# A change to a kernel

A Trainium2 kernel in raw Bass. Each change is traced through the code before it is run; then its result is given, and at the end why.

## The inputs

From the reference program:

~~~python
D_MODEL = 2048
BATCH = 1
SEQ = 256
DEPTH = 1
DEC_BATCH = 8
DEC_SEQ = 8
PAST_LEN = 256
PAGE_SIZE = 128
HEAD_DIM = 128
N_HEADS = D_MODEL // HEAD_DIM
N_ATT_HEADS = N_HEADS // 2
N_GDN_HEADS = N_HEADS - N_ATT_HEADS
W_ATT = N_ATT_HEADS * HEAD_DIM
W_GDN = N_GDN_HEADS * HEAD_DIM
D_IN = 3 * W_ATT + 4 * W_GDN + 2 * N_GDN_HEADS
MOBA_BLOCK = 256
MOBA_TOP_K = 3
Q_CHUNK = 16
GDN_CONV = 4
GDN_CHUNK = 64
D_FF = 256 * ((8 * D_MODEL // 3 + 255) // 256)
FFN_CONV = 3
NUM_BUCKETS = 32
MAX_DISTANCE = 128
EPS = 1e-6
NEG = -1e30
kernel_name = 'hymba_gdn_moba_convffn_step'
_drawn_inputs = setup_inputs
def setup_inputs(seed: int = 0) -> dict:
    key = jax.random.key(seed)
    ks = jax.random.split(key, 24)
    f32 = jnp.float32
    n_pages = PAST_LEN // PAGE_SIZE
    n_pool = (5 * DEC_BATCH * n_pages + 3) // 4
    def nrm(k, shape, s):
        return jax.random.normal(k, shape, f32) * s
    page_table = jax.random.permutation(ks[4], n_pool)[:DEC_BATCH * n_pages].reshape(DEC_BATCH, n_pages).astype(jnp.int32)
    dt = jnp.exp(jax.random.uniform(ks[12], (DEPTH, N_GDN_HEADS), f32, math.log(1e-3), math.log(1e-1)))
    return {
        'x_prompt': nrm(ks[0], (BATCH, SEQ, D_MODEL), 1.0),
        'x_sample': nrm(ks[1], (DEC_BATCH, DEC_SEQ, D_MODEL), 1.0),
        'cache_k': nrm(ks[2], (DEPTH, n_pool, PAGE_SIZE, N_ATT_HEADS, HEAD_DIM), 1.0),
        'cache_v': nrm(ks[3], (DEPTH, n_pool, PAGE_SIZE, N_ATT_HEADS, HEAD_DIM), 1.0),
        'page_table': page_table,
        'state_gdn': nrm(ks[5], (DEPTH, DEC_BATCH, N_GDN_HEADS, HEAD_DIM, HEAD_DIM), 0.1),
        'state_gdn_conv': nrm(ks[6], (DEPTH, DEC_BATCH, GDN_CONV - 1, 3 * W_GDN), 1.0),
        'state_ffn_conv': nrm(ks[7], (DEPTH, DEC_BATCH, FFN_CONV - 1, 2 * D_FF), 1.0),
        'rms_mix_w': 1.0 + nrm(ks[8], (DEPTH, D_MODEL), 0.02),
        'w_in': nrm(ks[9], (DEPTH, D_MODEL, D_IN), D_MODEL ** -0.5),
        'gdn_conv_w': nrm(ks[10], (DEPTH, GDN_CONV, 3 * W_GDN), GDN_CONV ** -0.5),
        'gdn_a_log': jnp.log(jax.random.uniform(ks[11], (DEPTH, N_GDN_HEADS), f32, 1.0, 16.0)),
        'gdn_dt_bias': dt + jnp.log(-jnp.expm1(-dt)),
        'gdn_norm_w': 1.0 + nrm(ks[13], (DEPTH, HEAD_DIM), 0.02),
        'w_out': nrm(ks[14], (DEPTH, D_MODEL, D_MODEL), D_MODEL ** -0.5),
        'rms_ffn_w': 1.0 + nrm(ks[15], (DEPTH, D_MODEL), 0.02),
        'w_up': nrm(ks[16], (DEPTH, D_MODEL, 2 * D_FF), D_MODEL ** -0.5),
        'ffn_conv_w': nrm(ks[17], (DEPTH, FFN_CONV, 2 * D_FF), FFN_CONV ** -0.5),
        'ffn_conv_b': nrm(ks[18], (DEPTH, 2 * D_FF), 0.02),
        'w_down': nrm(ks[19], (DEPTH, D_FF, D_MODEL), D_FF ** -0.5),
        'rel_bias': nrm(ks[20], (NUM_BUCKETS, N_ATT_HEADS), 0.5),
        'final_norm_w': 1.0 + nrm(ks[21], (D_MODEL,), 0.02),
    }
def setup_inputs(seed=0):
    import zlib
    import numpy as np
    out = dict(_drawn_inputs(seed))
    spreads = {}
    factors = {'gdn_norm_w': 6.364, 'rms_ffn_w': 2.745, 'ffn_conv_b': 4.121, 'final_norm_w': 2.765}
    for name, (base, spread) in spreads.items():
        noise = np.random.default_rng([zlib.crc32(name.encode()), seed]).standard_normal(out[name].shape)
        drawn = base * np.exp(spread * noise) if base else spread * noise
        out[name] = jnp.asarray(drawn.astype(out[name].dtype))
    for name, factor in factors.items():
        out[name] = (out[name] * factor).astype(out[name].dtype)
    return out
~~~

## The kernel

This version passes the check below. Parts that the changes do not touch are left out, as marked.

~~~python
import math
import numpy as np
import concourse.bass as bass
from concourse import mybir
F32 = mybir.dt.float32
F32R = mybir.dt.float32r
I32 = mybir.dt.int32
ACT = mybir.ActivationFunctionType
ALU = mybir.AluOpType
AX = mybir.AxisListType
P = 128
DM = 2048
KT = DM // P
SEQ, DB, DT = 256, 8, 8
NS = DB * DT
TOK = SEQ + NS
# ... lines 17 to 21 left out
NBK = 32
NEG = -1e30
EPS = 1e-6
SCALE = P ** -0.5
CQ = 4
CC = 256
RING = 4
BLK = 32
LEVELS = [1, 2, 4, 8, 16]
CONST_COLS = {}
def constants():
    i = np.arange(P)
    c, r = i[None, :], i[:, None]
    parts = {
        "ident": c == r,
        "ones": np.ones((P, P)),
        "upto": r <= c,
        "upto8": (r <= c) & (r // DT == c // DT),
        "same8": r // DT == c // DT,
        "negP": np.where(r <= c, 0.0, NEG),
        "neg8": np.where((r <= c) & (r // DT == c // DT), 0.0, NEG),
        "causal": np.where(c <= r, 0.0, NEG),
        "batch": (r // DT == np.arange(DB)[None, :]),
        "batch4": (r // DT % 4 == np.arange(4)[None, :]),
    }
    own = r % 32 // DT == np.arange(4)[None, :]
    parts["pick"] = np.broadcast_to(np.arange(33)[None, :] == 1, (P, 33))
# ... lines 49 to 54 stand in the diff
    parts["identB"] = cb == rb
    parts["blocks"] = c // BLK == r // BLK
    for s in LEVELS:
        parts[f"lev{s}"] = (rb // (2 * s) == cb // (2 * s)) & (rb // s != cb // s) & (rb < cb)
    m = np.arange(3 * P)
    n = np.maximum(2 * P - 1 - m, 0)
    nf = np.maximum(n, 1).astype(np.float32)
    half = NBK // 2
    large = half + (np.log(nf / np.float32(half)) / np.float32(math.log(128 / half)) * half).astype(np.int32)
    bucket = np.where(n < half, n, np.minimum(large, NBK - 1))
    parts["bucket"] = np.concatenate([bucket[None, :] == np.arange(NBK)[:, None], np.zeros((P - NBK, 3 * P))], 0)
    at = 0
    for k, v in parts.items():
        CONST_COLS[k] = (at, v.shape[1])
        at += v.shape[1]
    return np.concatenate([np.asarray(v, np.float32) for v in parts.values()], 1)
CONSTS = constants()
# ... lines 72 to 80 left out
    for name, pairs, per in PHASES:
# ... lines 82 to 111 left out
ROOT_AT = 6
# ... lines 113 to 122 left out
def gdn_steps(g):
# ... lines 124 to 157 left out
    for j in range(2):
        s += [("P", "us", g, j)] + ([("V", "um", g, 1)] if j == 0 else [])
        for h in (2 * j, 2 * j + 1):
            s += (tail[:1] if h == 1 else []) + [("V", "us", g, h), ("G", "so", g, h)]
    if g:
        s += [("P", "gs"), ("A", "gs"), ("G", "gs")]
# ... lines 164 to 166 left out
def att_steps(g):
    s = [("G", "pk", g, 0), ("G", "pk", g, 1)]
    s = s + [("G", "hk", g)] if g else [("G", "hk", g)] + s
    s += [("V", "hk", g), ("P", "hb", g), ("V", "hb", g)]
    for t in range(3):
        s += [("P", "kv", g, t), ("A", "kv", g, t), ("G", "kv", g, t)]
    s += [("G", "pv", g, 2), ("G", "pv", g, 0), ("G", "pv", g, 1), ("G", "pv", g, 3)]
    s += [("P", "S", g, 0), ("V", "S", g, 0), ("A", "E", g, 0)]
    for h in range(4):
        if h < 3:
# ... lines 177 to 201 stand in the diff
def ffn_param_steps():
    s = []
    for r in range(5):
        s += [("P", "fp", r), ("A", "fp", r)]
    return s
# ... lines 207 to 217 stand in the diff
PACE = {"P": 0.85, "A": 1, "V": 1, "G": 1}
SPREAD = {"delta": 1.4, "attention": 1.25}
PARTS = 4
LO_LATER = 8
EARLY_A = ("hk", "hb", "pk", "pv", "kv")
def gdn_first(x, start):
    if x[1] in ("qs", "nr"):
# ... lines 225 to 231 left out
def schedule():
# ... lines 233 to 242 left out
    chain = [(x, ROOT_AT + 1) for x in scalar_steps()]
# ... lines 244 to 252 left out
    order = [x for x, _ in chain]
# ... lines 254 to 256 left out
    at, i = 0, 0
# ... lines 258 to 295 left out
    n, at = {}, {}
# ... lines 297 to 318 left out
def heads(ap, n):
    return ap[:, 0:4 * n].rearrange("p (h n) -> p h n", h=4)
def build(nc, I, O):
# ... lines 322 to 326 left out
        def put(self, name, shape, dt=F32):
            size = 4 * int(np.prod(shape[1:]))
            t = nc.alloc_sbuf_tensor_at(name, shape, dt, offset=self.at)
            self.at += -(-size // 64) * 64
            assert self.at <= top, (name, self.at - top)
            return t
# ... lines 333 to 340 left out
    cst = sp_.put("consts", [P, CONSTS.shape[1]])
    small = sp_.put("small", [P, 704])
# ... lines 343 to 347 left out
    reg = [m.put(f"reg{g}", [P, 12, TOK]) for g in range(2)]
    zz_at = m.at
    zz = m.put("z_gate", [P, 8, TOK])
    work_at = m.at
# ... lines 352 to 370 left out
    S = m.put("state", [P, 4, P])
# ... lines 372 to 390 left out
    ssm2 = nc.alloc_sbuf_tensor_at("state_s2", [P, DB, P], F32, offset=xx_at)
    upto_hi = [nc.alloc_sbuf_tensor_at(f"upto_g_hi{i}", [P, 4, P], F32R, offset=o) for i, o in ((0, dec0_at), (1, setat))]
    upto_lo = [nc.alloc_sbuf_tensor_at(f"upto_g_lo{i}", [P, 4, P], F32R, offset=o) for i, o in ((0, kb_at), (1, tk_at))]
    umask = nc.alloc_sbuf_tensor_at("u_mask", [P, 4, P], F32, offset=setat + 4 * 2048)
    w = Span(work_at)
# ... lines 396 to 400 left out
    r0.at = mixer_at + 2 * 4 * DM
# ... lines 402 to 404 left out
    abT = r0.put("ab_t", [P, TOK])
    rsb0 = r0.put("rb_rows", [P, 3 * P])
    a = Span(work_at)
    vt = a.put("v_tok", [P, 3, 4, P])
    kst_at = a.at
    pz = a.put("probs_z", [P, 2, 4 * (P + DT)])
# ... lines 411 to 428 stand in the diff
    fnewT = fm.put("ffn_new_t", [P, 2 * FT, 18])
    hf = fm.put("hid", [P, 2, 2, TOK])
    fue = fm.put("ffn_ext", [P, 2, 2, 338])
    sqb = fm.put("squares", [P, 2, 2, TOK])
    rs2 = fm.put("root", [P, TOK])
    assert fm.at <= zz_at
    frow = nc.alloc_sbuf_tensor_at("ffn_rows", [P, 20, P], F32, offset=zz_at)
    zhi = nc.alloc_sbuf_tensor_at("gated_hi", [P, 8, TOK], F32R, offset=mixer_at + 4 * 4 * TOK)
    zlo = nc.alloc_sbuf_tensor_at("gated_lo", [P, 8, TOK], F32R, offset=zz_at)
    fm = Span(work_at)
# ... lines 439 to 442 left out
    yo = nc.alloc_sbuf_tensor_at("y_rows", [P, 3, DM], F32, offset=yo_at)
# ... lines 444 to 447 left out
    psB = nc.alloc_psum_tensor("ps_small", [P, 4, 512], F32)
    b0, b1, b2, b3 = (psB[:, i, :] for i in range(4))
    def C(name, n=P, m_=None):
        at, width = CONST_COLS[name]
        return cst[0:n, at:at + (width if m_ is None else m_)]
    cols = {}
    at = 0
# ... lines 455 to 463 left out
    def diagonal(ap):
        return ap.rearrange("p (j x) -> p j x", j=4)[:, :, 0:P].rearrange("p j (h t) -> p j h t", h=4)[:, :, :, 0:DT]
# ... lines 466 to 485 left out
    done = {"P": sem("pe_step"), "V": sem("dve_step"), "A": sem("act_step"), "G": sem("pool_step")}
    link_sem = {"V": sem("dve_link"), "A": sem("act_link"), "G": sem("pool_link")}
# ... lines 488 to 492 left out
    rb_out, rb_copied, hk_in, kv_out = sem("rb_out"), sem("rb_copied"), sem("hankel_in"), [sem(f"kv_out{i}") for i in range(2)]
    pk_in = [sem(f"k_pages_in{i}") for i in range(2)]
# ... lines 495 to 500 left out
    fin = {k: sem("fin_" + k) for k in ("sq", "sqs", "ss", "ms", "mt", "mr", "r", "w", "t", "ev", "half", "x7", "y0", "y1", "out", "nt", "ne", "no")}
    links = {"V": 0, "A": 0, "G": 0}
    def link(e, E, ins):
        links[E] += 1
        ins.then_inc(link_sem[E], 1)
        e.wait_ge(link_sem[E], links[E])
    def after(e, *key):
        e.wait_ge(done[key[0]], TALLY[key])
# ... lines 509 to 519 left out
        at = 512 * (q if t < 2 else q % 2)
# ... lines 521 to 551 left out
        name, p, q, per = CHUNKS[c]
# ... lines 553 to 561 left out
    with block:
        @block.sync
        def _(sp):
            def load(slot, src, use):
                sp.dma_start(raw[:, slot], src).then_inc(raw_in[slot], 16)
            prompt = I["x_prompt"][0].rearrange("(t p) d -> p t d", p=P)
            sample = I["x_sample"].rearrange("b t d -> (b t) d")
            def x_quarter(q):
                cols_ = slice(512 * q, 512 * q + 512)
                sp.dma_start(xraw[:, 0:2, cols_], prompt[:, :, cols_]).then_inc(x_in[q], 16)
                if q == 0:
                    sp.dma_start(cst[:, 0:P], I["consts"][:, 0:P]).then_inc(ident_in, 16)
                sp.dma_start(xraw[0:NS, 2, cols_], sample[:, cols_]).then_inc(x_in[q], 16)
# ... lines 575 to 582 left out
            sp.dma_start(cst[:, P:], I["consts"][:, P:]).then_inc(consts_in, 16)
# ... lines 584 to 587 left out
            def up_source(i, q):
                pp_, kind, kq = q // 8, (q // 4) % 2, UP_ROWS[q % 4]
                rows = w_up[kq * CQ * P:(kq + 1) * CQ * P, :].rearrange("(k p) n -> p k n", p=P)
# ... lines 591 to 601 left out
            for it in range(NLOOP):
                for t in range(48):
                    half, q = t // 24, t % 24
# ... lines 605 to 623 left out
        def _(act):
            def finish(ins):
                ins.then_inc(done["A"], 1)
            def hi_part(c, slot, use):
                act.wait_ge(raw_in[slot], use * 16 + 16)
                if not isinstance(c, int) or c >= RING:
                    act.wait_ge(mm_done, c - RING + 1)
                act.activation(whi[:, slot], raw[:, slot], ACT.Copy).then_inc(hi_done, 1)
# ... lines 632 to 664 left out
            def step(x):
# ... lines 666 to 743 left out
                elif name == "o":
                    rows = out_rows(k[1])
                    after(act, "P", "os", *k)
                    finish(act.activation(bv[rows].rearrange("p h d -> p (h d)"), b2[rows], ACT.Copy))
                elif name == "oq":
                    rows = out_rows(k[1])
# ... lines 750 to 756 left out
                elif name == "kv":
# ... lines 758 to 764 left out
                    if 3 * g + t >= 2:
                        act.wait_ge(kv_out[t % 2 if g == 0 else (t + 1) % 2], 32 * ((3 * g + t) // 2))
                    if g == 1:
                        act.wait_ge(kv_out[t % 2], 32 * (1 if t == 1 else 2))
                    k_bank, v_bank = (b0, b1) if t == 1 else (b2, b3)
                    act.activation(kst[0:n, (3 * g + t) % 2].rearrange("p h d -> p (h d)"), k_bank[0:n], ACT.Copy)
                    finish(act.activation(vt[0:n, t].rearrange("p h d -> p (h d)"), v_bank[0:n], ACT.Copy))
                elif name == "E":
                    g, h = k
                    after(act, "V", "S", g, h)
                    s_ = sc[:, h % 2]
                    r_ = ast[:, h % 2]
                    act.activation(s_[:, 0:256], s_[:, 0:256], ACT.Exp, bias=r_[:, 0:1], accum_out=r_[:, 2:3])
                    finish(act.activation(s_[:, 256:384], s_[:, 256:384], ACT.Exp, bias=r_[:, 1:2], accum_out=r_[:, 3:4]))
                elif name == "T":
                    g, h = k
                    after(act, "P", "T", g, h)
                    finish(act.activation(pt[:, h % 2], b2[:, 0:384], ACT.Copy))
                elif name == "O":
# ... lines 784 to 792 stand in the diff
                    finish(act.activation(sc[:, q, 0:TOK], sc[:, q, 0:TOK], ACT.Exp, bias=ast[:, q, 0:1], accum_out=ast[:, q, 2:3]))
                elif name == "PT":
# ... lines 795 to 802 stand in the diff
                elif name == "OT":
# ... lines 804 to 814 stand in the diff
                    act.wait_ge(mm_done, FIRST["wg"])
                    after(act, "A", "OT", g, 1)
                    finish(act.activation(xhi[:, 4 * g:4 * g + 4, :], reg[g][:, 0:4, :], ACT.Copy))
                elif name == "fload":
                    act.wait_ge(mm_done, FIRST["wa0"])
                    act.dma_start(frow[0:88, 0:3, :], I["ffn_conv_w"][0].rearrange("m (f c) -> f m c", c=P)).then_inc(fl_in, 16)
                    act.dma_start(frow[0:88, 3, :], I["ffn_conv_b"][0].rearrange("(f c) -> f c", c=P)).then_inc(fl_in, 16)
# ... lines 822 to 824 left out
                elif name == "fp":
                    r = k[0]
                    after(act, "P", "fp", r)
                    finish(act.activation(pF[:, :, 4 * r:4 * r + 4].rearrange("p f j -> p j f"),
                                          psB[:, r % 2, 0:4 * 88].rearrange("p (j f) -> p j f", j=4), ACT.Copy))
# ... lines 830 to 887 left out
            def f_hi(wv, par, pair):
                act.wait_ge(f["h"], wv + 1)
                act.activation(hhi[:, par, 2 * pair:2 * pair + 2, :], hf[:, pair], ACT.Copy).then_inc(f["hhi"], 1)
# ... lines 891 to 902 left out
            for it in range(NLOOP):
                for t in range(48):
                    half, q = t // 24, t % 24
# ... lines 906 to 911 left out
            def new_rows_out(r):
                m_ = min(4, 18 - 4 * r)
                act.wait_ge(fin["nt"], r + 1)
                act.activation(frow[0:88, 4 * r:4 * r + m_, :],
                               psA[0:88, r % 4, 0:m_ * P].rearrange("p (j c) -> p j c", j=m_), ACT.Copy).then_inc(fin["ne"], 1)
# ... lines 917 to 925 left out
            def rows_of_y(q):
                for t in range(3):
                    rows = y_rows(t, q)
                    act.wait_ge(fin["t"], 3 * q + t + 1)
                    act.activation(yo[rows, t, y_cols(t, q)], psA[rows, t, :], ACT.Copy).then_inc(fin["ev"], 1)
# ... lines 931 to 954 left out
            act.activation(yo[:, 1, 0:1024], yo[:, 1, 0:1024], ACT.Copy, scale=root_).then_inc(fin["y1"], 1)
            act.activation(yo[:, 1, 1024:1536], yo[:, 1, 1024:1536], ACT.Copy, scale=root_)
            act.wait_ge(fin["t"], 11)
            act.activation(yo[:, 1, 1536:2048], psA[:, 1, :], ACT.Copy, scale=root_).then_inc(fin["y1"], 1)
        @block.vector
        def _(dve):
            def finish(ins):
                ins.then_inc(done["V"], 1)
            def chain(ins):
                link(dve, "V", ins)
            def tt(out, a_, b_, op):
                return dve.tensor_tensor(out, a_, b_, op)
            def lo_part(c, slot):
                dve.wait_ge(hi_done, c + 1)
                dve.tensor_tensor(wlo[:, slot], raw[:, slot], whi[:, slot].bitcast(F32), ALU.subtract).then_inc(lo_done, 1)
            def evac(n):
                name, p = PAIRS[n]
                bank = 2 * (n % 2)
# ... lines 973 to 980 left out
                if name[0] == "a":
# ... lines 982 to 985 left out
                    tt(reg[g][:, kind * 4 + h:kind * 4 + h + 2, :], two, over_heads(root1, 2), ALU.mult).then_inc(evac_done, 1)
# ... lines 987 to 1012 left out
            def add_pair(m_):
# ... lines 1014 to 1016 left out
                bank = 2 * (n % 2)
                k0 = 2 * out_pair(name, p)
                x = xres[:, k0:k0 + 2, :]
                tt(x, psA[:, bank:bank + 2, 0:TOK], x, ALU.add).then_inc(add_done, 1)
# ... lines 1021 to 1029 left out
            def step(x):
# ... lines 1031 to 1078 left out
                    dve.tensor_copy(sm("ab", P, 0, 32), b1[:, 0:32])
                    chain(dve.tensor_copy(sm("ab", NS, 32, 48), b1[0:NS, 32:48]))
# ... lines 1081 to 1225 left out
                elif name == "oc":
                    g, u = k
                    rows = out_rows(u)
# ... lines 1229 to 1246 left out
                elif name == "o1":
                    u = k[1]
                    rows = out_rows(u)
                    after(dve, "A", "oq", *k)
                    chain(dve.tensor_reduce(of_sample("so", u, 0, 4), pp[rows, :, :], AX.X, ALU.add))
                    finish(dve.scalar_tensor_tensor(out=of_sample("ro", u, 0, 4), in0=of_sample("so", u, 0, 4), scalar=1.0 / P,
                                                    in1=of_sample("eq", u, 4 * u, 4 * u + 4), op0=ALU.mult, op1=ALU.add))
                elif name == "o2":
                    u = k[1]
                    rows = out_rows(u)
# ... lines 1257 to 1273 left out
                elif name == "us":
# ... lines 1275 to 1281 left out
                    bank = h % 2 * 2
# ... lines 1283 to 1298 left out
                elif name == "S":
                    g, h = k
                    after(dve, "P", "S", g, h)
                    s_ = sc[:, h % 2]
                    b_ = psB[:, h % 2, :]
                    if h == 0:
                        after(dve, "V", "hk", g)
                    dve.scalar_tensor_tensor(out=s_[:, 0:256], in0=b_[:, 0:256], scalar=SCALE, in1=bm[:, h, :],
                                             op0=ALU.mult, op1=ALU.add)
                    chain(dve.scalar_tensor_tensor(out=s_[:, 256:384], in0=b_[:, 256:384], scalar=SCALE,
                                                   in1=bm[:, h, P:2 * P], op0=ALU.mult, op1=ALU.add))
                    dve.tensor_reduce(ast[:, h % 2, 0:1], s_[:, 0:256], AX.X, ALU.max, negate=True)
                    finish(dve.tensor_reduce(ast[:, h % 2, 1:2], s_[:, 256:384], AX.X, ALU.max, negate=True))
                elif name == "N":
                    g, h = k
                    s_ = sc[:, h % 2]
                    after(dve, "A", "E", g, h)
                    r_ = ast[:, h % 2]
                    chain(dve.reciprocal(r_[:, 4:6], r_[:, 2:4]))
# ... lines 1318 to 1339 stand in the diff
                elif name == "SN":
                    q = k[1]
                    after(dve, "A", "SE", *k)
                    chain(dve.reciprocal(ast[:, q, 4:5], ast[:, q, 2:3]))
                    finish(dve.tensor_scalar(sc[:, q, 0:TOK], sc[:, q, 0:TOK], ast[:, q, 4:5], None, ALU.mult))
                elif name == "mg":
                    g = k[0]
                    after(dve, "A", "mg", g)
                    four = slice(4 * g, 4 * g + 4)
                    finish(tt(zlo[:, four, :], zz[:, four, :], zhi[:, four, :].bitcast(F32), ALU.subtract))
                elif name == "ma":
                    g = k[0]
                    after(dve, "A", "ma", g)
                    four = slice(4 * g, 4 * g + 4)
                    finish(tt(xlo[:, four, :], reg[g][:, 0:4, :], xhi[:, four, :].bitcast(F32), ALU.subtract))
# ... lines 1355 to 1387 left out
            def second_mean():
                dve.wait_ge(ssq2, 1)
                dve.tensor_scalar(rs2[:, :], b3[:, 0:TOK], 1.0 / DM, EPS, ALU.mult, ALU.add).then_inc(rms_v, 1)
# ... lines 1391 to 1444 left out
            def f_add(blk, d):
                dve.wait_ge(mm_done, down_start(blk) + d + 1)
                x = xres[:, 2 * d:2 * d + 2, :]
                bank = 2 * (d % 2)
                tt(x, psB[:, bank:bank + 2, 0:TOK], x, ALU.add).then_inc(f["add"], 1)
# ... lines 1450 to 1462 left out
            dve.memset(small[0:1, 0:1], 0.0).then_inc(f["add"], 2)
# ... lines 1464 to 1472 left out
            for it in range(NLOOP):
                for t in range(48):
                    half, q = t // 24, t % 24
# ... lines 1476 to 1505 left out
            for j in range(2):
                if j:
                    dve.wait_ge(mm_done, down_start(NB - 1) + 8)
                else:
                    dve.wait_ge(fin["half"], 1)
                tt(xres[:, 14 + j, :], psB[:, 2 + j, 0:TOK], xres[:, 14 + j, :], ALU.add).then_inc(fin["x7"], 1)
# ... lines 1512 to 1526 left out
            scale(every, 0, slice(0, 1024)).then_inc(fin["y0"], 1)
            scale(every, 0, slice(1024, 1536))
            dve.wait_ge(fin["t"], 10)
            scale(every, 0, slice(1536, 2048), psA[:, 0, :]).then_inc(fin["y0"], 1)
            scale(low, 2, slice(0, 1024)).then_inc(fin["y0"], 1)
            scale(high, 2, slice(0, 512))
            dve.wait_ge(fin["t"], 12)
            scale(high, 2, slice(512, 1024), psA[high, 2, :]).then_inc(fin["y0"], 1)
        @block.tensor
        def _(pe):
            def finish(ins):
                ins.then_inc(done["P"], 1)
# ... lines 1539 to 1555 left out
            def project(c):
# ... lines 1557 to 1573 left out
                bank = 2 * (n % 2)
# ... lines 1575 to 1582 left out
            def turn(out, in_, n):
                return pe.transpose(out, in_, C("ident", n, n))
# ... lines 1585 to 1591 left out
            def step(x):
# ... lines 1593 to 1623 left out
                elif name == "ab":
                    after(pe, "V", "wab")
                    after(pe, "V", "root")
                    for kk_ in range(KT):
                        at = 32 * (kk_ % 4)
                        ins = pe.matmul(b0[at:at + 32, 0:TOK], wabs[:, kk_, :], xres[:, kk_, :], start=kk_ < 4, stop=kk_ >= KT - 4,
                                        skip_group_check=True)
# ... lines 1631 to 1800 left out
                elif name == "ot":
                    n = unit(k[1])[0]
                    rows = out_rows(k[1])
# ... lines 1804 to 1836 left out
                elif name == "gs":
                    pe.wait_ge(new_done, 12)
                    after(pe, "V", "us", 1, 2)
                    rows = gnew[:, :, :].rearrange("p r f -> p (r f)")
# ... lines 1841 to 1863 left out
                elif name == "T":
                    g, h = k
                    after(pe, "V", "N", g, h)
                    if h == 0:
                        after(pe, "A", "kv", g, 2)
                    s_ = sc[:, h % 2]
                    turn(b2[:, 0:P], s_[:, 256:384], P)
                    turn(b2[:, P:2 * P], s_[:, 0:P], P)
                    finish(turn(b2[:, 2 * P:3 * P], s_[:, P:2 * P], P))
                elif name == "O":
                    g, h = k
                    after(pe, "A", "T", g, h)
                    if h:
                        after(pe, "A", "O", g, h - 1)
                    pe.matmul(b3[:, 0:SEQ], vt[:, 0, h, :], pt[:, h % 2, 0:SEQ], start=True, stop=False)
                    finish(pe.matmul(b3[:, P:SEQ], vt[:, 1, h, :], pt[:, h % 2, SEQ:SEQ + P], start=False, stop=True))
                elif name == "hb":
                    g = k[0]
                    after(pe, "V", "hk", g)
                    after(pe, *(("A", "OT", 0, 1) if g else ("V", "oz", 1, 2)))
                    if g == 0:
                        after(pe, "A", "gs")
# ... lines 1886 to 1926 stand in the diff
                    for j in range(4):
                        pe.wait_ge(pv_in[j], 32 * (2 * g + q + 1))
                        for i in range(2):
                            for h in range(4):
                                at = P * j + 32 * h
                                pe.matmul(b3[32 * h:32 * h + 32, 384:512], pz[:, i, at:at + 32], vp[:, j, i, h, :],
                                          start=j == 0 and i == 0, stop=False, skip_group_check=True)
                    for h in range(4):
                        ins = pe.matmul(b3[32 * h:32 * h + 32, 384:512], po[0:NS, 32 * h:32 * h + 32], vt[0:NS, 2, h, :],
                                        start=False, stop=True, skip_group_check=True)
# ... lines 1937 to 1943 stand in the diff
                    if r >= 2:
                        after(pe, "A", "fp", r - 2)
                    for j in range(4):
                        ins = turn(psB[:, r % 2, 88 * j:88 * j + 88], frow[0:88, 4 * r + j, :], 88)
                    finish(ins)
                else:
# ... lines 1950 to 1955 left out
            def up(c, blk, q):
# ... lines 1957 to 1964 left out
                bank = 2 * (pair % 2)
                products(c, q % RING, psA[:, bank:bank + 2, :], UP_ROWS[turn_] * CQ, turn_ == 0, turn_ == 3, xhi, xlo)
            def down(c, blk, d, par, first_tile=None):
# ... lines 1968 to 1971 left out
                bank = 2 * (d % 2)
# ... lines 1973 to 1979 left out
            for it in range(NLOOP):
                for t in range(48):
                    half, q = t // 24, t % 24
# ... lines 1983 to 2038 left out
        def _(pool):
            def finish(ins):
                ins.then_inc(done["G"], 1)
# ... lines 2042 to 2069 left out
            def step(x):
# ... lines 2071 to 2125 left out
                elif name == "so":
                    g, h = k
                    if h == 4:
                        after(pool, "V", "st", g, 1)
                        pool.dma_start(O["sp"][0, 0, 4 * g:4 * g + 4].rearrange("h d e -> d h e"), S[:, :, :]).then_inc(st_out, 16)
                    else:
                        after(pool, "V", "us", g, h)
                        head = STATE_HEADS[h]
                        pool.dma_start(O["ss"][0, :, 4 * g + head].rearrange("b d e -> d b e"), state(head)).then_inc(s_out[head], 16)
                elif name == "gs":
                    after(pool, "A", "gs")
                    rows_p = 72
                    gp_ = O["gcp"][0, 0].rearrange("r (f c) -> (r f) c", c=P)
                    gs_ = O["gcs"][0].rearrange("b r (f c) -> (b r f) c", c=P)
# ... lines 2140 to 2144 left out
                elif name == "rbcopy":
                    pool.wait_ge(rb_out, 16)
                    pool.dma_start(rb_copies, rb_dram.unsqueeze(1).broadcast_to([NH, P, 3 * P])).then_inc(rb_copied, 16)
                elif name == "hk":
                    g = k[0]
                    if g == 0:
                        pool.wait_ge(rb_copied, 16)
# ... lines 2152 to 2158 stand in the diff
                    g, t = k
                    n, c0 = unit(t)
                    after(pool, "A", "kv", g, t)
                    hs = slice(4 * g, 4 * g + 4)
                    for key, tile_ in (("k", kst[0:n, (3 * g + t) % 2]), ("v", vt[0:n, t])):
                        if t < 2:
                            out = O[key + "p"][0, 0, c0:c0 + n, hs]
                        else:
                            out = O[key + "s"][0, :, :, hs].rearrange("b t h d -> (b t) h d")
                        pool.dma_start(out, tile_).then_inc(kv_out[(3 * g + t) % 2], 16)
                elif name in ("pk", "pv"):
                    g, b = k
                    if (g, name, b) == (0, "pk", 0):
                        pool.wait_ge(pt_in, 16)
                    page = [pool.value_load(ptab[0:1, 2 * b + i:2 * b + i + 1], min_val=0, max_val=n_pool - 1) for i in range(2)]
# ... lines 2174 to 2180 stand in the diff
                        if b > 3 or g:
                            after(pool, "P", "PV", *((g, 0) if b > 3 else (0, 1)))
                        cache, tile_, arrived = I["cache_v"], vp, pv_in
                    if (g, name, b) == (0, "pk", 0):
                        after(pool, "V", "um", 1, 1)
                        pool.wait_ge(st_out, 32)
                    elif (g, name, b) == (0, "pv", 2):
                        pool.wait_ge(gs_out, 16 * 7)
                    elif (g, name, b) == (0, "pv", 0):
                        after(pool, "V", "us", 1, 3)
                        for i in range(4):
                            pool.wait_ge(s_out[i], 32)
                    for i in range(2):
                        src = cache[0].rearrange("n s h d -> n s (h d)")[bass.DynSlice(page[i], 1), :, 512 * g:512 * g + 512]
                        pool.dma_start(tile_[:, slot, i].rearrange("p h d -> p (h d)"), src.rearrange("a s c -> (a s) c"))\
                            .then_inc(arrived[slot], 16)
                elif name == "qz":
                    g = k[0]
# ... lines 2199 to 2205 stand in the diff
                    for i in range(2):
                        pool.wait_ge(kv_out[i], 32 * 3)
                    finish(pool.memset(fue[:, :, :, 0:2], 0.0))
                else:
                    raise KeyError(x)
            def square_sum(p, squared, summed):
                pool.wait_ge(squared, p + 1)
# ... lines 2213 to 2216 left out
                    link(pool, "G", pool.tensor_tensor(two[:, 0, :], two[:, 0, :], two[:, 1, :], ALU.add))
# ... lines 2218 to 2266 left out
            for it in range(NLOOP):
                for t in range(48):
                    half, q = t // 24, t % 24
# ... lines 2270 to 2272 left out
            pool.dma_start(O["fcp"][0, 0].rearrange("r (f c) -> f r c", c=P), frow[0:88, 0:2, :]).then_inc(fin["no"], 16)
# ... lines 2274 to 2283 left out
            for i in range(2):
                        pool.wait_ge(kv_out[i], 32 * 3)
# ... lines 2286 to 2288 left out
_OUTS = [("yp", (1, SEQ, DM)), ("ys", (DB, DT, DM)), ("kp", (1, 1, SEQ, NH, P)), ("vp", (1, 1, SEQ, NH, P)),
# ... lines 2290 to 2292 left out
def kernel(**inputs):
# ... lines 2294 to 2298 left out
    I = {n[3:-5]: nc.dram_tensor(n, a.shape, mybir.dt.from_np(a.dtype), kind="ExternalInput").ap() for n, a in arrays.items()}
    O = {n: nc.dram_tensor(f"out_{n}_dram", s, F32, kind="ExternalOutput").ap() for n, s in _OUTS}
# ... lines 2301 to 2303 left out
~~~

## The check

Each version is built for the chip and then run in the instruction-level simulator with its race detector on. The run must end, and the outputs must be finite and agree with the reference within bounds. A version can fail by a data race, a semaphore race, a deadlock, NaN or inf, wrong values, a read of memory that it has not written, or a refusal by the build. The simulator fills memory that was never written with NaN and refuses most reads of bytes that still belong to an earlier tile. The race detector takes semaphore waits and drains, with what follows from them, as order. Queue order serves between TensorE's matmuls and transposes, except in the row-tile case below; on another engine it does not order a compute instruction's write after an earlier compute instruction's read, whatever the distance. It also counts as data races, when nothing orders them, two engines on one PSUM bank and 32-partition quadrant, reads included; two matmuls from different row tiles of one tiling mode into one bank and quadrant; and two Pool instructions in which different Q7 cores both read or both write the same 16 partitions, the cores being counted from each operand's start partition. A wait on an engine's compute instruction covers its earlier compute instructions. Most reads of SBUF or PSUM bytes last written under another tensor's name are refused, padding included.

## Change 1, to the kernel above

~~~diff
--- before.py
+++ after.py
@@ -49,6 +49,7 @@
     parts["norms8"] = r == 32 * (np.arange(8)[None, :] % 4) + np.arange(8)[None, :] // 4
     parts["rep8"] = r == np.arange(32)[None, :] % DT
     parts["own"] = own
+    parts["ownscale"] = np.where(own, SCALE, 0.0)
     parts["ownneg"] = np.where(own, 0.0, NEG)
     cb, rb = np.arange(BLK)[None, :], r % BLK
     parts["four16"] = np.arange(16)[None, :] == r % 32
@@ -177,25 +178,17 @@
             s += [("P", "S", g, h + 1), ("V", "S", g, h + 1)]
         s += [("V", "N", g, h), ("P", "T", g, h), ("A", "T", g, h)] + ([("A", "E", g, h + 1)] if h < 3 else [])
         s += [("P", "O", g, h), ("A", "O", g, h)]
-    s += [("P", "kt", g, 0), ("G", "qz", g), ("A", "kt", g, 0), ("V", "kt", g, 0), ("V", "qz", g, 0)]
-    soft = []
-    for q in range(2):
-        for b in range(4 * q, 4 * q + 4):
-            s += [("P", "SS", g, b)]
-            if b < DB - 2:
-                s += [("G", "pk", g, b + 2)]
-            s += soft[:1]
-            if b < DB - 1:
-                s += [("P", "kt", g, b + 1)] + soft[1:3] + [("A", "kt", g, b + 1), ("V", "kt", g, b + 1)]
-            soft = soft[3:]
-            if b == 3:
-                s += [("V", "SS", g, 0), ("V", "qz", g, 1), ("A", "SE", g, 0), ("V", "SN", g, 0)]
-                soft = [("P", "PT", g, 0), ("A", "PT", g, 0), None,
-                        ("P", "PV", g, 0), ("A", "PV", g, 0), None,
-                        ("P", "OT", g, 0), ("A", "OT", g, 0), None]
-            s = [x for x in s if x]
-            if ("P", "PV", g, 0) in s and ("G", "pv", g, 4) not in s:
-                s += [("G", "pv", g, 4 + j) for j in range(4)]
+    s += [("G", "qz", g), ("A", "qr", g, 0, 0), ("A", "qr", g, 0, 1)]
+    soft = {2: [("P", "PT", g, 0), ("A", "PT", g, 0)],
+            3: [("P", "PV", g, 0), ("A", "PV", g, 0), ("P", "OT", g, 0), ("A", "OT", g, 0)] + [("G", "pv", g, 4 + j) for j in range(4)]}
+    for p in range(DB // 2):
+        for b in (2 * p, 2 * p + 1):
+            s += [("V", "kt", g, b)] + ([("G", "pk", g, b + 2)] if b < DB - 2 else [])
+        if p == 2:
+            s += [("V", "SN", g, 0)]
+        s += [("P", "SS", g, p)] + soft.get(p, [])
+        if p == 1:
+            s += [("V", "SS", g, 0), ("A", "qr", g, 1, 0), ("A", "SE", g, 0), ("A", "qr", g, 1, 1)]
     s += [("V", "SS", g, 1), ("A", "SE", g, 1), ("V", "SN", g, 1), ("P", "PT", g, 1), ("A", "PT", g, 1), ("P", "PV", g, 1),
           ("A", "PV", g, 1), ("P", "OT", g, 1), ("A", "OT", g, 1)]
     return s
@@ -207,11 +200,11 @@
 LENGTH = {
     "P": {"nr": 14, "np": 6, "cg": 5, "kk": 12, "tk": 6, "tv": 6, "pl": 11, "dx": 13, "ph": 6, "dh": 9, "pf": 8, "df": 9, "u": 9,
           "os": 12, "ot": 6, "gs": 7,
-          "ks": 9, "us": 12, "sh": 11, "kv": 12, "S": 11, "O": 12, "kt": 10, "hb": 6, "SS": 6, "PT": 4, "PV": 16, "OT": 2, "ab": 30},
-    "A": {"sc2": 25, "sc5": 24, "ab": 10, "qs": 15, "nc": 8, "pl": 8, "o": 10, "oq": 3, "kv": 16, "E": 14, "SE": 9, "gs": 10, "kt": 8, "PT": 9, "fp": 22},
+          "ks": 9, "us": 12, "sh": 11, "kv": 12, "S": 11, "O": 12, "hb": 6, "SS": 13, "PT": 4, "PV": 16, "OT": 2, "ab": 30},
+    "A": {"sc2": 25, "sc5": 24, "ab": 10, "qs": 15, "nc": 8, "pl": 8, "o": 10, "oq": 3, "kv": 16, "E": 14, "SE": 9, "gs": 10, "qr": 16, "PT": 9, "fp": 22},
     "V": {"sc1": 11, "sc3": 50, "sc4": 15, "ss": 0, "gt": 5, "dm": 15, "dc": 1, "kk": 20, "kq": 9, "tk": 0, "bv": 0,
           "o2": 13, "oz": 1, "dx": 15, "dh": 4, "df": 17, "dg": 6, "ks": 8, "st": 0, "oc": 18, "o1": 0, "um": 0, "us": 33, "hk": 8,
-          "S": 16, "N": 9, "SS": 15, "SN": 7, "kt": 8, "hb": 12, "qz": 3},
+          "S": 16, "N": 9, "SS": 26, "SN": 7, "kt": 14, "hb": 12},
     "G": {"rn": 5, "or": 3, "so": 0, "si": 0, "gs": 0, "zm": 8, "zv": 0, "kv": 0, "pk": 0, "pv": 0, "hk": 110, "mk": 14, "xd": 0, "qz": 0},
 }
 AHEAD = {"P": 0, "A": -1, "V": -1, "G": -4}
@@ -411,18 +404,19 @@
     kst = nc.alloc_sbuf_tensor_at("k_tok", [P, 2, 4, P], F32, offset=kst_at)
     po = a.put("probs_own", [P, P])
     ktp_at = a.at
-    ktp = a.put("k_t_past", [P, 4, 2 * P])
+    a.put("k_t_past", [P, 4, 2 * P])
     bm = nc.alloc_sbuf_tensor_at("bias_q", [P, 4, 2 * P], F32, offset=ktp_at)
     bs = a.put("bias_s", [P, 2 * P + 96])
     sc = a.put("scores", [P, 2, 384])
     pt_at = a.at
     pt = a.put("probs_t", [P, 2, 384])
-    qz = nc.alloc_sbuf_tensor_at("q_z", [P, 4 * (P + DT)], F32, offset=pt_at)
     kp = a.put("k_pages", [P, 2, 2, 4, P])
     vp_at = a.at
     vp = a.put("v_pages", [P, 4, 2, 4, P])
     ob = a.put("o_tok", [P, P])
-    ast = a.put("att_small", [P, 2, 8])
+    ast = small[:, 640:656].rearrange("p (a b) -> p a b", a=2)
+    qr = [nc.alloc_sbuf_tensor_at("q_rep0", [P, 4, 4, BLK], F32, offset=pt_at), a.put("q_rep1", [P, 4, 4, BLK])]
+    kT = nc.alloc_sbuf_tensor_at("k_t_blocks", [P, 2, (ktp_at - work_at) // 4], F32, offset=work_at)
     gst = nc.alloc_sbuf_tensor_at("gdn_new_rows", [P, 6, P], F32, offset=ue_at)
     fm = Span(mixer_at)
     pF = fm.put("ffn_params_t", [P, 2 * FT, 20])
@@ -784,9 +778,15 @@
                     g, h = k
                     after(act, "P", "O", g, h)
                     finish(act.activation(reg[g][:, h, 0:SEQ], b3[:, 0:SEQ], ACT.Copy))
-                elif name == "kt":
-                    after(act, "P", "kt", *k)
-                    finish(act.activation(ktp[:, :, 0:P], heads(b0, P), ACT.Copy))
+                elif name == "qr":
+                    g, q, half = k
+                    after(act, "A", "O", g, 3)
+                    if g:
+                        after(act, "P", "SS", 0, 3)
+                    for i in (2 * half, 2 * half + 1):
+                        for d in range(4):
+                            ins = act.activation(qr[q][32 * i:32 * i + 32, d], reg[g][32 * d:32 * d + 32, 0:4, SEQ + 32 * q:SEQ + 32 * q + 32], ACT.Copy)
+                    finish(ins)
                 elif name == "SE":
                     q = k[1]
                     after(act, "V", "SS", *k)
@@ -795,8 +795,8 @@
                     after(act, "P", "PT", *k)
                     after(act, "G", "qz", k[0])
                     for i in range(2):
-                        act.activation(diagonal(pz[:, i, :]), b3[:, i * P:i * P + P].rearrange("p (h j t) -> p j h t", h=4, j=4), ACT.Copy)
-                    finish(act.activation(po[0:NS, :], b3[0:NS, 256:384], ACT.Copy))
+                        act.activation(diagonal(pz[:, i, :]), b0[:, 256 + i * P:384 + i * P].rearrange("p (h j t) -> p j h t", h=4, j=4), ACT.Copy)
+                    finish(act.activation(po[0:NS, :], b1[0:NS, 256:384], ACT.Copy))
                 elif name == "PV":
                     after(act, "P", "PV", *k)
                     finish(act.activation(ob[:, :], b3[:, 384:512], ACT.Copy))
@@ -804,11 +804,11 @@
                     g, q = k
                     after(act, "P", "OT", *k)
                     finish(act.activation(reg[g][:, 0:4, SEQ + 32 * q:SEQ + 32 * q + 32],
-                                          b3[:, 0:P].rearrange("p (h s) -> p h s", h=4), ACT.Copy))
+                                          b3[:, 256:384].rearrange("p (h s) -> p h s", h=4), ACT.Copy))
                 elif name == "mg":
                     g = k[0]
                     after(act, "V", "oz", g, 2)
-                    after(act, "P", "SS", 0, DB - 1)
+                    after(act, "P", "SS", 0, 3)
                     finish(act.activation(zhi[:, 4 * g:4 * g + 4, :], zz[:, 4 * g:4 * g + 4, :], ACT.Copy))
                 elif name == "ma":
                     g = k[0]
@@ -1318,22 +1318,27 @@
                     dve.tensor_scalar(s_[:, 0:256], s_[:, 0:256], r_[:, 4:5], None, ALU.mult)
                     finish(dve.tensor_scalar(s_[:, 256:384], s_[:, 256:384], r_[:, 5:6], None, ALU.mult))
                 elif name == "kt":
-                    after(dve, "P", "kt", *k)
-                    finish(dve.tensor_copy(ktp[:, :, P:2 * P], heads(b1, P)))
-                elif name == "qz":
-                    g, q = k
-                    after(dve, "G", "qz", g)
-                    if q:
-                        after(dve, "P", "SS", g, 3)
-                    finish(dve.tensor_copy(diagonal(qz), reg[g][:, 0:4, SEQ + 32 * q:SEQ + 32 * q + 32]
-                                           .rearrange("p h (j t) -> p j h t", j=4)))
+                    g, b = k
+                    dve.wait_ge(pk_in[b % 2], 32 * (DB // 2 * g + b // 2 + 1))
+                    if b == 0:
+                        after(dve, "A", "O", g, 3)
+                        for i in range(2):
+                            dve.wait_ge(kv_out[i], 32 * ((2, 1), (3, 3))[g][i])
+                    elif b > 1:
+                        after(dve, "P", "SS", g, b // 2 - 1)
+                    finish(dve.transpose(kT[:, b % 2, 0:1024], kp[:, b % 2].rearrange("p i h d -> p (i h d)")))
                 elif name == "SS":
                     g, q = k
-                    after(dve, "P", "SS", g, 4 * q + 3)
+                    after(dve, "P", "SS", g, 2 * q + 1)
                     after(dve, "V", "hb", g)
                     o_ = 2 * P + 32 - 32 * q
-                    dve.scalar_tensor_tensor(out=sc[:, q, 0:256], in0=b2[:, 0:256], scalar=SCALE, in1=bs[:, 0:256],
-                                             op0=ALU.mult, op1=ALU.add)
+                    order = lambda ap: ap.rearrange("p (i a t) -> p a i t", i=2, a=4)
+                    past, total = order(sc[:, q, 0:256]), order(bs[:, 0:256])
+                    for j in range(4):
+                        at = CONST_COLS["ownscale"][0] + j
+                        chain(dve.scalar_tensor_tensor(out=past, in0=psB[:, 0:4, 64 * j:64 * j + 64].rearrange("p a (i t) -> p a i t", i=2),
+                                                       scalar=cst[:, at:at + 1], in1=total, op0=ALU.mult, op1=ALU.add))
+                        total = past
                     chain(dve.scalar_tensor_tensor(out=sc[:, q, 256:TOK], in0=b2[:, 256:TOK], scalar=SCALE,
                                                    in1=bs[:, o_:o_ + NS], op0=ALU.mult, op1=ALU.add))
                     finish(dve.tensor_reduce(ast[:, q, 0:1], sc[:, q, 0:TOK], AX.X, ALU.max, negate=True))
@@ -1886,41 +1891,32 @@
                     for h in range(4):
                         ins = pe.matmul(b2[32 * h:32 * h + 32, 0:P + DT], C("rep8"), bm[:, h, 0:P + DT], start=True, stop=True)
                     finish(ins)
-                elif name == "kt":
-                    g, b = k
-                    pe.wait_ge(pk_in[b % 2], 32 * (DB // 2 * g + b // 2 + 1))
-                    if b == 0:
-                        after(pe, "A", "O", g, 3)
-                    else:
-                        after(pe, "A", "kt", g, b - 1)
-                        after(pe, "V", "kt", g, b - 1)
-                    for i, bank in ((0, b0), (1, b1)):
-                        for h in range(4):
-                            ins = turn(bank[:, h * P:(h + 1) * P], kp[:, b % 2, i, h, :], P)
-                    finish(ins)
                 elif name == "SS":
-                    g, b = k
-                    q, j = b // 4, b % 4
-                    after(pe, "A", "kt", g, b)
-                    after(pe, "V", "kt", g, b)
-                    if j == 0:
-                        after(pe, "V", "qz", g, q)
+                    g, p = k
+                    q, half = p // 2, p % 2
+                    after(pe, "V", "kt", g, 2 * p + 1)
+                    if half == 0:
+                        after(pe, "A", "qr", g, q, 1)
                         if q:
                             after(pe, "V", "SS", g, 0)
                         for h in range(4):
                             pe.matmul(b2[32 * h:32 * h + 32, 256:TOK], reg[g][:, h, SEQ + 32 * q:SEQ + 32 * q + 32],
                                       reg[g][:, 4 + h, SEQ:TOK], start=True, stop=True)
-                    for h in range(4):
-                        ins = pe.matmul(b2[32 * h:32 * h + 32, 0:256], qz[:, P * j + 32 * h:P * j + 32 * h + 32], ktp[:, h, :],
-                                        start=j == 0, stop=j == 3, skip_group_check=True)
+                    keys = kT[:, :, 0:1024].rearrange("p s (i h d) -> p s i h d", i=2, h=4)
+                    for d in range(4):
+                        for h in range(4):
+                            for i in range(4):
+                                rows = slice(32 * i, 32 * i + 32)
+                                ins = pe.matmul(psB[32 * h:32 * h + 32, i, P * half:P * half + P], qr[q][rows, d, h, :],
+                                                keys[rows, :, :, h, 32 * d:32 * d + 32], start=d == 0, stop=d == 3)
                     finish(ins)
                 elif name == "PT":
                     q = k[1]
                     after(pe, "V", "SN", *k)
                     after(pe, *(("A", "OT", k[0], 0) if q else ("A", "O", k[0], 3)))
-                    turn(b3[:, 0:P], sc[:, q, 0:P], P)
-                    turn(b3[:, P:2 * P], sc[:, q, P:2 * P], P)
-                    finish(turn(b3[0:NS, 2 * P:3 * P], sc[:, q, 2 * P:TOK], P))
+                    turn(b0[:, 256:384], sc[:, q, 0:P], P)
+                    turn(b0[:, 384:512], sc[:, q, P:2 * P], P)
+                    finish(turn(b1[0:NS, 256:384], sc[:, q, 2 * P:TOK], P))
                 elif name == "PV":
                     g, q = k
                     after(pe, "A", "PT", g, q)
@@ -1937,7 +1933,7 @@
                     finish(ins)
                 elif name == "OT":
                     after(pe, "A", "PV", *k)
-                    finish(turn(b3[:, 0:P], ob[:, :], P))
+                    finish(turn(b3[:, 256:384], ob[:, :], P))
                 elif name == "fp":
                     r = k[0]
                     pe.wait_ge(fl_in, 16 * (2 + DB))
@@ -2152,7 +2148,7 @@
                         pool.wait_ge(s_out[2], 32)
                         after(pool, "P", "us", 1, 1)
                     else:
-                        after(pool, "P", "SS", 0, DB - 1)
+                        after(pool, "P", "SS", 0, 3)
                     src = bass.AP(rb_copies.tensor, 4 * g * P * 3 * P + P - 1, [[3 * P - 1, P], [P * 3 * P, 4], [1, 2 * P]])
                     pool.dma_start(bm[:, :, :], src).then_inc(hk_in, 16)
                 elif name == "kv":
@@ -2174,7 +2170,7 @@
                     if name == "pk":
                         slot = b % 2
                         if b > 1 or g:
-                            after(pool, "P", "kt", *((g, b - 2) if b > 1 else (0, DB - 2 + b)))
+                            after(pool, "V", "kt", *((g, b - 2) if b > 1 else (0, DB - 2 + b)))
                         cache, tile_, arrived = I["cache_k"], kp, pk_in
                     else:
                         slot = b % 4
@@ -2199,7 +2195,6 @@
                     after(pool, "A", "O", g, 3)
                     for i in range(2):
                         pool.wait_ge(kv_out[i], 32 * ((2, 1), (3, 3))[g][i])
-                    pool.memset(qz[:, :], 0.0)
                     finish(pool.memset(pz[:, :, :], 0.0))
                 elif name == "fz":
                     after(pool, "V", "ma", 1)
~~~

### Trace

1. Hunks in order.
- Constants: `ownscale` added, 4 columns.
- `att_steps`: `kt` leaves PE and ACT for DVE, `SS` becomes four double-batch steps, `qr` is new on ACT, and `PT`, `PV`, `OT` of q=0 are placed after `SS` 2 and 3.
- `LENGTH`: new estimates.
- Allocations: `ktp` loses its reader, `qz` goes, `ast` moves to `small[:, 640:656]`, `qr` and `kT` are added.
- ACT: `qr`, plus `PT` reading b0/b1 and `OT` reading b3[256:384].
- DVE: `kt` as a transpose, `SS` over four banks.
- PE: `SS` with row tiles, `PT` into b0/b1, `OT` into b3[256:384].
- Pool: wait keys renamed, `qz` memset removed.

2. Is `ownscale` right? Per partition it holds SCALE where `r % 32 // DT == j`, else 0. It is written by the constants load like `own`, and the column count comes from `CONSTS.shape[1]`. It closes.

3. Does `kT` trample live data? From `work_at`: `vt` is 3·4·128·4 = 6144 B, `pz` 2·544·4 = 4352 B, `po` 512 B, so `ktp_at - work_at` is 11008 B. Slot 0 takes bytes 0–4095, which are `vt` tiles 0 and 1; slot 1 takes 11008–15103, the first half of `bm`. `vt[0:NS, 2]`, used by `PV`, lies at 4096 and up and survives, as do `pz` and `po`.
`kt` 0 waits `"A", "O", g, 3`, which follows the last prompt reads of `vt` and `bm` (O waits T, T waits N, N waits E, E waits `S`). It also waits `kv_out`, so the stores of the `vt` tiles have landed. The g=1 load of `bm` waits `P SS 0 3`. The trampling is harmless.

4. Is the transpose algebra right? The VectorE transpose is by 32×32 blocks, per the Trainium skill's VectorE page. Rows 32a+x, column block (i,h,d), then hold dimension 32d+x of keys 32a..32a+31 of page i.
`keys[rows, :, :, h, 32*d:32*d+32]` has 2·2·32 = 128 columns, ordered (slot, page, key). `qr[q][rows, d, h, :]` holds dimensions 32d.. of 32 queries. Summing d = 0..3 gives full dot products for key block a in bank a, columns 64j+32i+t with j = 2·half+slot. DVE reads `psB[:, 0:4, 64*j:64*j+64]` as (a,i,t) and writes index i·128+a·32+t. It matches. Each `stt` has one PSUM input, which is legal.

5. Do row tiles collide? Row tile i writes only bank i, so different row tiles have different banks. The own-score matmul into b2 uses K=128, another tiling mode. `start=d == 0` clears bits in bank i × quadrant h; only one group is open there, because half 0 is finished before half 1 starts. Cleared bits do not touch data, so columns 0:128 and b2[256:TOK] stay.

6. Are `qr` and `kp` ordered? `qr[0]` overlays `pt`; `A O g 3` follows every read of `pt`, and for g=1 `P SS 0 3` covers the earlier reads. All 4·4 partition blocks are copied before `SS` reads them: PE waits `A qr g q 1`. `kt` b ≥ 2 waits `SS` b//2−1, so a slot is read before reuse. Pool's `pk` b+2 waits `V kt b`. These close.

7. `ast`: whether `small[:, 640:656]` is free cannot be seen, since the column map is left out. S writes columns 0:2 before E reads them, and E writes columns 2:4 before N reads them.

8. Now `PT` 0 in its new banks. The PE order is `SS` 2, `PT` 0, `SS` 3. `PT` writes b0[256:512] and b1[256:384]; ACT then reads both. Does `SS` 3 wait for that read? With half=1 its only wait is `after(pe, "V", "kt", g, 2 * p + 1)`, that is `kt` 7. `kt` 6 and 7 wait `pk_in` and `P SS 2`; earlier on DVE stands `SN` 0. None of these follows `A PT 0`. So PE may write b0[:, 128:256] and b1[:, 128:256] while ACT reads the same banks in the same quadrants. The columns are disjoint, but the PSUM page makes the collision a matter of bank × quadrant. Previously `PT` sat in b3, away from the b0–b2 that `kt` and `SS` wrote. Only a projection wait that happens to fall between could order this; those lines are left out.

9. Next, DVE `SS` 1 against `PV` 0. After `SS` 3 the PE list has `PV` 0 and `OT` 0, then `V SS 1`. DVE waits `P SS 3` and `V hb`, then reads `psB[:, 0:4, ...]` four times, b3[0:256] included. `PV` 0 waits `A PT 0` and `pv_in[j]`, then writes b3[32h:32h+32, 384:512]: bank 3, all quadrants. Neither waits for the other. ACT's `PV` 0 and `OT` 0 also read b3, and PE's `OT` 0 writes b3[256:384], in the same window.
Does some later wait of DVE cover them? `PT` 1 waits `V SN 1` and `A OT 0`, which is too late. In the old code DVE `SS` read only b2 while `PV` used b3, so no such wait was needed. The overlap stays unordered on every printed line.

10. Does `SS` 0 → `SS` 2 show the same gap? `SS` 2 waits `after(pe, "V", "SS", g, 0)`, so the first DVE read is fenced before banks are rewritten, and `PT` 0 waits `V SN 0`. That half closes; only the second half lacks the fence.

11. Weighing. Arithmetic, aliasing and operand rules hold as far as printed. At least two places have engines on one PSUM bank and quadrant with nothing between: ACT `PT` 0 against PE `SS` 3 on b0/b1, and DVE `SS` 1 against PE `PV`/`OT` 0 and ACT on b3. The first is met in the g=0 half, the second soon after, and both recur for g=1. Interleaved projection waits, unseen, would have to order all of them by chance. The forecast is a PSUM bank race, with the `ast` column placement a lesser doubt.

Verdict before the run: it fails with a data race (chance of passing: 22 in 100).

### Result

The version was refused by the build.

~~~text
AssertionError: scalar_tensor_tensor: in1 lowers to [[352, 128], [32, 4], [128, 2], [1, 32]], which has 3 free dimensions of more than one element; the compiler back end takes at most two besides the partition dimension (contiguous dimensions merge: slice or rearrange the operand so that they do, or issue one scalar_tensor_tensor per outer index) (the compiler back end: "ScalarTensorTensor instruction requires 2D or 3D inputs")
  line 2296, in kernel: build(nc, I, O)
  line 959, in build: @block.vector
  line 1382, in _: step(x)
  line 1339, in step: chain(dve.scalar_tensor_tensor(out=past, in0=psB[:, 0:4, 64 * j:64 * j + 64].rearrange("p a (i t) -> p a i t", i=2),
~~~

## Trying a fix

The message refuses `in1` of DVE step `SS`. `bs` has 2 * P + 96 = 352 columns, hence the partition term [352, 128]. The change's `order` view turns `bs[:, 0:256]` into a, i, t: [32, 4], [128, 2], [1, 32]. No neighbouring pair merges, because t spans 32 of the 128 elements to the next i, and four steps of 32 come before it. The output view has the same three dimensions; `in0` has steps 512, 32 and 1, of which i and t merge. A repair must give every operand at most two free dimensions while keeping (slice, page, key) sums. One instruction per page i does this: PSUM is (a, t), and each 128-column half of `sc` and `bs` is contiguous. The waits between successive j must stay. The other printed `scalar_tensor_tensor` operands fit the limit.

~~~diff
--- before.py
+++ after.py
@@ -1333,10 +1333,15 @@
                     after(dve, "V", "hb", g)
                     o_ = 2 * P + 32 - 32 * q
-                    order = lambda ap: ap.rearrange("p (i a t) -> p a i t", i=2, a=4)
-                    past, total = order(sc[:, q, 0:256]), order(bs[:, 0:256])
+                    past, total = sc[:, q, 0:256], bs[:, 0:256]
                     for j in range(4):
                         at = CONST_COLS["ownscale"][0] + j
-                        chain(dve.scalar_tensor_tensor(out=past, in0=psB[:, 0:4, 64 * j:64 * j + 64].rearrange("p a (i t) -> p a i t", i=2),
-                                                       scalar=cst[:, at:at + 1], in1=total, op0=ALU.mult, op1=ALU.add))
+                        for i in range(2):
+                            page = slice(P * i, P * i + P)
+                            ins = dve.scalar_tensor_tensor(out=past[:, page].rearrange("p (a t) -> p a t", a=4),
+                                                           in0=psB[:, 0:4, 64 * j + 32 * i:64 * j + 32 * i + 32],
+                                                           scalar=cst[:, at:at + 1],
+                                                           in1=total[:, page].rearrange("p (a t) -> p a t", a=4),
+                                                           op0=ALU.mult, op1=ALU.add)
+                        chain(ins)
                         total = past
                     chain(dve.scalar_tensor_tensor(out=sc[:, q, 256:TOK], in0=b2[:, 256:TOK], scalar=SCALE,
~~~

Each operand now has two free dimensions or one, so the refusal should go. Page 0 and page 1 write disjoint halves, and the chained page 1 instruction also covers page 0 before the next j. The build refusal hid the run, so the bank overlaps of steps 8 and 9, `PT` 0 against `SS` 3 and `SS` 1 against `PV` 0, may now show unless left-out projection waits order them. The placement of `ast` stays a lesser doubt. Failure is somewhat likelier than success. Chance of passing: 36 in 100.

The patched version failed with a data race.

~~~text
PsumBankConflict: PSUM bank conflict (core 0): PE WRITE(ps_small) and the earlier Activation READ(ps_small) both use PSUM bank 4, partitions 0-31, and nothing orders them: the earlier instruction is Activation instruction #324 and engine PE is only synchronized with Activation instructions through #321. Two engines may not access one 2048-byte PSUM bank within the same 32-partition quadrant at the same time, reads included and whether or not their bytes overlap (here partitions 0-127 on Activation and 0-31 on PE): the bank is one single-ported RAM per partition and the hardware does not arbitrate. On trn2 the NEFF runs to completion and NRT reports TRAINIUM_NC_ERROR_TYPE_PSUM_COLLISION (NRT_EXEC_COMPLETED_WITH_ERR, code 1004), a colliding read can return corrupted data and a colliding Activation or DVE write is mostly dropped; measured for every pairing of a PE write, an Activation read or write and a DVE read or write in one block, clean across quadrants and across banks. Order the two with a semaphore wait, or put them on different banks. (neuron-cc's scheduler fences such pairs, i
~~~

### A second try, on top of the first

The build now passes, so the first cause and patch were right; the refusal had hidden the fault of step 8. Bank 4 is likely b0. Activation's 128-partition read in `PT` 0 meets PE's 0-31 write, likely `SS` 3 with h = 0; PE knows Activation only through #321, not #324. The cut message ends at the scheduler's fences. In the `q` = 1, `half` = 1 case PE waits only for `kt` 7, which does not follow `A PT 0`. PE has to wait for `A PT 0` before that half, after its own `PT` 0. Step 9's overlap on b3 is the same slip: DVE `SS` 1 must wait for `A OT 0`, which follows `PV` 0 and `OT` 0. Delaying PE `PV` 0 instead would reverse the listed order and could deadlock.

~~~diff
--- before.py
+++ after.py
@@ -1332,4 +1332,6 @@
                     after(dve, "P", "SS", g, 2 * q + 1)
                     after(dve, "V", "hb", g)
+                    if q:
+                        after(dve, "A", "OT", g, 0)
                     o_ = 2 * P + 32 - 32 * q
                     past, total = sc[:, q, 0:256], bs[:, 0:256]
@@ -1908,4 +1910,6 @@
                             pe.matmul(b2[32 * h:32 * h + 32, 256:TOK], reg[g][:, h, SEQ + 32 * q:SEQ + 32 * q + 32],
                                       reg[g][:, 4 + h, SEQ:TOK], start=True, stop=True)
+                    if q and half:
+                        after(pe, "A", "PT", g, 0)
                     keys = kT[:, :, 0:1024].rearrange("p s (i h d) -> p s i h d", i=2, h=4)
                     for d in range(4):
~~~

`A PT 0` ends every read of b0/b1 before `SS` 3 writes. `A OT 0` ends the PE writes and ACT reads of b3 before DVE reads it, and `PT` 1 already follows `SN` 1. Both waits point backwards in `att_steps`, so they should not close a cycle, though the left-out interleaving with projections could still make one. The `ast` columns and values have not yet been proved. Success is likelier than not. Chance of passing: 66 in 100.

The patched version passed the check.

The run confirms the two-dimension operands. Together with the race reported before it, it fits the reading that `PT` 0 and `SS` 3 needed order, though both fences went in at once. It shows no deadlock and no fault over `ast`; the patched version was not run on a chip. The patch cures both faults and gives up the overlap of `SS` 3 with ACT `PT` 0 and of DVE `SS` 1 with `PV` 0 and `OT` 0. The printed waits leave the b3 accesses unordered, but neither fence was run alone, so no run shows the need of the one on b3; a left-out wait could order them. Taking bank 4 as b0 was a guess at left-out lines.

## Why change 1 failed

The deciding rule comes from the build's message: at most two free dimensions per `scalar_tensor_tensor` operand, counted after merging. Before the change `SS` passed plain slices such as `bs[:, 0:256]`; the change's `order` view of that slice has three free dimensions, none of which merge. The second rule is that of the Trainium skill's PSUM page: two engines on one bank and quadrant need order, even at disjoint columns. `PT` used to sit in b3, away from `SS` and the key transposes.

On a chip. The build refuses this version, so no program exists and nothing reaches a chip.

The trace in hindsight. Step 4 went wrong. It wrote the index "i·128+a·32+t" itself and closed with "Each `stt` has one PSUM input, which is legal", testing the memory space only; it never counted the free dimensions of the operands after merging. Step 11 repeats the slip when it says that "operand rules hold as far as printed", and the verdict forecast a data race where the build refused the program.

Step 3 also slips: `bm` is 4·256·4 = 4096 B, so slot 1 of `kT` covers all of it, not the first half; the waits it cites still close that place.

Step 8 holds: once the build passed, the race detector reported a PE write against an earlier Activation read, which fits its pair. The overlap of step 9 follows from the printed waits, but no run reported it, and the patched version fenced it in the same try. Step 7's doubt over `ast` did not show in the passing run.

To carry over. When a change feeds a sliced or rearranged view with several dimensions to `scalar_tensor_tensor`, write the step and count of every operand, merge what is contiguous, and check that at most two free dimensions remain.
